# A change to a kernel

A Trainium2 kernel in raw Bass. Each change is traced through the code before it is run; then its result is given, and at the end why.

## The inputs

From the reference program:

~~~python
D_MODEL = 1024
BATCH = 1
SEQ = 256
DEPTH = 1
N_META = 16
MIX_WIDTH = D_MODEL
POOL_WIDTH = MIX_WIDTH // 2
POOL_WINDOWS = (2, 4, 8, 16)
N_POOL_GROUPS = 4
POOL_GROUP = POOL_WIDTH // N_POOL_GROUPS
GLA_HEADS = 4
GLA_VDIM = MIX_WIDTH - POOL_WIDTH
GLA_HEAD_V = GLA_VDIM // GLA_HEADS
GLA_KDIM = GLA_VDIM // 2
GLA_HEAD_K = GLA_KDIM // GLA_HEADS
GATE_RANK = 16
GATE_NORMALIZER = 16.0
CHUNK = 64
N_GROUPS = 4
EXPERTS_PER_GROUP = 4
N_EXPERTS = N_GROUPS * EXPERTS_PER_GROUP
TOP_K_IN_GROUP = 2
EXPERT_HIDDEN = D_MODEL // 4
EPS = 1e-6
IN_COLS = POOL_WIDTH + 2 * GLA_KDIM + 2 * GLA_VDIM + GATE_RANK
SPLIT_POINTS = (POOL_WIDTH,
                POOL_WIDTH + GLA_KDIM,
                POOL_WIDTH + 2 * GLA_KDIM,
                POOL_WIDTH + 2 * GLA_KDIM + GLA_VDIM,
                POOL_WIDTH + 2 * GLA_KDIM + 2 * GLA_VDIM)
DEPTH_2 = 2
GRID_W = 64
CTX_LEN = 256
HEAD_DIM = 64
MIX_WIDTH_2 = D_MODEL
A_HEADS = 6
A_KV = 2
A_WINDOW = 128
A_BLOCK = 128
def setup_inputs(seed=0):
    out = dict(first_inputs(seed))
    for name, value in second_inputs(seed + 1).items():
        if name != "x":
            out[name + "_2"] = value
    return out
def setup_inputs(seed=0):
    import zlib
    import numpy as np
    out = dict(_drawn_inputs(seed))
    spreads = {}
    factors = {'b_router_group': 6.407,
     'b_router_expert': 8.0,
     'b_ada_2': 2.781,
     'norm_ffn1_2': 8.0,
     'norm_mix_2': 8.0,
     'q_norm_glob_2': 8.0,
     'k_norm_glob_2': 8.0,
     'sink_win_2': 8.0,
     'rpb_nbr_2': 8.0,
     'norm_ffn2_2': 8.0,
     'norm_final_2': 2.821}
    for name, (base, spread) in spreads.items():
        noise = np.random.default_rng([zlib.crc32(name.encode()), seed]).standard_normal(out[name].shape)
        drawn = base * np.exp(spread * noise) if base else spread * noise
        out[name] = __import__('jax').numpy.asarray(drawn.astype(out[name].dtype))
    for name, factor in factors.items():
        out[name] = (out[name] * factor).astype(out[name].dtype)
    return out
~~~

## The kernel

This version passes the check below. Parts that the changes do not touch are left out, as marked.

~~~python
from contextlib import ExitStack
import numpy as np
import concourse.bass as bass
from concourse import mybir
ALU = mybir.AluOpType
ACT = mybir.ActivationFunctionType
F32 = mybir.dt.float32
F32R = mybir.dt.float32r
AX_X = mybir.AxisListType.X
P = 128
D = 1024
KD = D // P
N_META, SEQ, CTX = 16, 256, 256
# ... lines 14 to 20 stand in the diff
N_EXPERTS = N_GROUPS * PER_GROUP
HID = D // 4
# ... lines 23 to 28 left out
HD = 64
# ... lines 30 to 50 left out
def shape_constants():
    p = np.arange(P)
    base = np.zeros((P, 264), np.float32)
# ... lines 54 to 77 left out
    before = (p[:, None] < p[None, :]) / D
# ... lines 79 to 82 left out
    return base, att, np.concatenate([cnt, before, places], axis=1).astype(np.float32)
class Signal:
    def __init__(self, sem, base):
        self.sem, self.base = sem, base
# ... lines 87 to 91 left out
def program(nc, a, out):
    with ExitStack() as ctx:
# ... lines 94 to 96 left out
        def signal(role, total):
            if role not in counted:
                counted[role] = [sem(role), 0]
            s, base = counted[role]
# ... lines 101 to 117 left out
        h1 = sb("h1", [P, KD, T1])
# ... lines 119 to 124 left out
        base = sb("base", [P, 264])
# ... lines 126 to 144 left out
        ps = ctx.enter_context(nc.psum_tensor("ps", [P, 8, 512], F32))
        def carve(names, offset=0):
            at, got = start + offset, {}
            for name, shape, dt in names:
                size = 4 * int(np.prod(shape[1:]))
                got[name] = nc.alloc_sbuf_tensor_at(name, shape, dt, offset=at)
                at += (size + 31) // 32 * 32
            assert at - start <= region_bytes, (at - start, names)
# ... lines 153 to 168 stand in the diff
                    ("gated_up", [P, 2, HID], F32), ("hid", [P, 2, HID], F32), ("ut_hi", [P, 2, D], F32R),
                    ("ut_lo", [P, 2, D], F32R), ("place", [P, 2, SLOTS], F32R), ("place_t", [P, TILES, SEQ], F32R)])
        RT = carve([("table", [P, TABLE], F32)], 62464)
        RR = carve([("wr", [P, KD, 20], F32), ("wr_hi", [P, KD, 20], F32R), ("wr_lo", [P, KD, 20], F32R),
# ... lines 173 to 180 left out
        RQ = carve([("sq_rows", [P, KD, SEQ], F32)], 81920)
        R3 = carve([("hf_hi", [P, FFN_F, T2], F32R), ("hf_lo", [P, FFN_F, T2], F32R)])
        R4 = carve([("proj2", [P, PROJ2, T2], F32), ("k_sw", [P, 2, T2], F32), ("vt", [P, 5, 4, P], F32),
                    ("s", [P, 3, 2, T2], F32), ("pT", [P, 2, 2, T2], F32), ("bias_rev", [P, 2, C_HEADS * SEQ], F32),
                    ("att", [P, 1152], F32), ("sink", [P, A_HEADS], F32), ("neg_sink", [P, A_HEADS], F32),
                    ("st", [P, 4, 4, 4], F32)])
# ... lines 187 to 193 stand in the diff
        table = RT["table"]
        (wr, wr_hi, wr_lo, rb, lgT, lg, r4a, r4b, r4c, oh_g, r1a, r1b, r1c, pg, r16, oh1, prob, at4, slot, share, slot_inv,
         size4, rank4, key4, first4, pair16, of_rank, oh_r, rank32, split16, group_order) = RR.values()
# ... lines 197 to 310 left out
        ev = {k: sem("ev_" + k) for k in (
            "low_zero", "low_split", "low_sum", "low_out", "win_zero", "windows", "z_sum", "z_ln", "b_sum", "exps",
            "keys", "pooled_sum", "pooled_hi", "pooled_out", "o_inv", "o_spread", "gla_high", "sel_set", "chunk_turned", "chunk_rows", "scores", "scores_out", "causal",
            "o_sum", "o_out", "chunk_state", "state", "silu_r", "o_sq", "o_ms", "o_root", "sc_made", "r_split", "gla_out", "gated", "logits", "logits_out", "logits_turned", "g_shift", "g_exp",
            "out_left", "out_right", "fin_sq", "ctx_ms", "ctx_mean", "ctx_root", "ctx_rstd", "e_shift", "e_exp",
            "h_turned", "h_high", "h_low", "group_hot", "positions", "counts", "places", "order_known", "gathered", "x_high", "x_low",
# ... lines 317 to 324 left out
        for l in range(2):
            n = len(score_units(l))
            pairs = 16 if l == 0 else 8
            attn.append(dict(
# ... lines 329 to 331 left out
                bias=signal("at_bias", 1), scores=signal("at_scores", n), logits=signal("at_logits", n),
# ... lines 333 to 417 left out
               "l1_f1a": (27, 8, 9, 5, 2), "l1_f1b": (35, 1, 1, 1, 0)}
# ... lines 419 to 424 stand in the diff
        def ada_of_unit(ada, i):
# ... lines 426 to 446 left out
        def _(sp):
            def rows(dst, src, s):
                sp.dma_start(dst, src).then_inc(s, 16)
# ... lines 450 to 452 left out
            def unit(u, parts):
                before = raw_prior[u]
                if before is not None:
                    sp.wait_ge(hi_done.sem, before + 1)
                    sp.wait_ge(lo_done.sem, before + 1)
                for n, (dst, src) in enumerate(parts(eighths(u) if M0 <= u < M1 else raw[:, raw_of[u], :])):
                    sp.dma_start(dst, src).then_inc(ld_first if u == M0 and n < 2 else raw_full[raw_of[u]], 16)
# ... lines 460 to 496 left out
            sp.wait_ge(ev["low_zero"], 1)
            sp.dma_start(glr_raw[:, :, 0:16], a["w_in"][0].rearrange("(k p) n -> p k n", p=P)[:, :, 2048:2064]).then_inc(ld_small, 16)
            sp.dma_start(wgu[:, :], a["w_gate_up"][0]).then_inc(ld_small, 16)
            linear(st_in1, a["w_in"][0], 0, range(1, 3), IN1)
            sp.dma_start(poolw[:, :, :], a["pool_w"][0].rearrange("g c d -> c g d")).then_inc(ld_pool, 16)
            sp.dma_start(cnt[:, :, :], a["cnt"][:, 0:4 * T1].rearrange("p (g t) -> p g t", g=4)[:, :, T1 - 8:T1]).then_inc(ld_pool, 16)
            rows(ctx_rows[:, :, :], a["ctx_2"][0].rearrange("(t p) d -> p t d", p=P), ld_ctx)
            linear(st_in1, a["w_in"][0], 0, range(3, 8), IN1)
            def expert_units(i, group):
# ... lines 506 to 508 left out
                def up_half(j):
                    def parts(r):
                        r = by_eighths(r)
                        n = 2 if i == 0 and j == 0 else 4
                        return [(r[:, 2 * k + m:2 * k + 2 * n:2, :], of(a[w])[:, 4 * j + k:4 * j + k + n, :])
                                for k in range(0, 4, n) for m, w in enumerate(("w_expert_gate", "w_expert_up"))]
                    return parts
                def down_parts(r):
                    r = by_eighths(r)
                    v = a["w_expert_down"][0].rearrange("e (k p) (c n) -> p e k c n", p=P, n=HID)
                    v = v[:, bass.ds(group * PER_GROUP + i % PER_GROUP, 1), :, :, :].rearrange("p o k c n -> p (o k) c n")
                    return [(r[:, 4 * k:4 * k + 4, :], v[:, k, :, :]) for k in range(2)]
                return up_half(0), up_half(1), down_parts
            linear(st_out1, a["w_out"][0], 0)
            sp.wait_ge(ev["o_sum"], 4)
            sp.dma_start(table[:, :], a["cnt"][:, 4 * T1:4 * T1 + TABLE]).then_inc(ld_table, 16)
            sp.dma_start(wr[:, :, 0:4], a["w_router_group"][0].rearrange("(k p) n -> p k n", p=P)).then_inc(ld_router, 16)
            sp.dma_start(wr[:, :, 4:20], a["w_router_expert"][0].rearrange("(k p) n -> p k n", p=P)).then_inc(ld_router, 16)
            sp.dma_start(rb[:, 0:4], a["b_router_group"][0:1, :].to_broadcast([P, 4])).then_inc(ld_router, 16)
            sp.dma_start(rb[:, 4:20], a["b_router_expert"][0:1, :].to_broadcast([P, 16])).then_inc(ld_router, 16)
            sp.wait_ge(ev["order_known"], 1)
# ... lines 530 to 541 left out
            for l in range(2):
# ... lines 543 to 551 left out
                sp.wait_ge(acc_free.sem, L["q"]["g0"])
                sp.dma_start(att[:, :], a["att"]).then_inc(ld_att, 16)
                sp.dma_start(sink[:, :], a["sink_win_2"][l:l + 1, :].to_broadcast([P, A_HEADS])).then_inc(ld_att, 16)
                linear(L["kv"], a["w_in_2"][l], D, range(0, 3))
                for r in range(GRID_H):
# ... lines 557 to 559 left out
                    for h in range(C_HEADS):
                        src = bass.AP(rp.tensor, off + h * RPB_H * RPB_W, [[1, GRID_W], [RPB_W, GRID_H], [1, GRID_W]])
                        dst = bias_rev[p0:p0 + GRID_W, r // 2, SEQ * h:SEQ * h + SEQ]
                        sp.dma_start(dst.rearrange("p (r c) -> p r c", r=GRID_H), src).then_inc(ld_bias, 16)
# ... lines 564 to 566 left out
            for t in range(2):
                sp.wait_ge(ev["out_left"], t + 1)
                sp.wait_ge(ev["out_right"], t + 1)
                sp.dma_start(out[0, P * t:P * t + P, :], o_rows[:, t, :]).then_inc(st_out, 16)
            sp.wait_ge(st_out, 32)
        @block.scalar
        def _(act):
            chain = [0]
            def link(ins):
                chain[0] += 1
                ins.then_inc(act_chain.sem, 1)
                act.wait_ge(act_chain.sem, chain[0])
            def split_hi(u):
                if u >= N_UNITS:
                    return
                if u == M0:
                    act.wait_ge(unit_done.sem, w_prior[u] + 1)
                    act.wait_ge(ld_first, 32)
                    nc.scalar.copy(w_view(w_hi, u_hi, u)[:, 0:4, :], raw_view(u)[:, 0:4, :]).then_inc(ev["first_high"], 1)
                    act.wait_ge(raw_full[raw_of[u]], 32 * raw_count[u] + 32)
                    nc.scalar.copy(w_view(w_hi, u_hi, u)[:, 4:KD, :], raw_view(u)[:, 4:KD, :]).then_inc(hi_done.sem, 1)
# ... lines 588 to 593 left out
                nc.scalar.copy(w_view(w_hi, u_hi, u), raw_view(u)).then_inc(hi_done.sem, 1)
# ... lines 595 to 629 left out
            def plain_high_rows(nm, T, convert=None):
                n = norm_of[nm]
                act.wait_ge(n["ms"].sem, n["ms"].at(n["n_ms"]))
                if nm in BY_TOKENS:
                    nc.scalar.activation(tok_inv[:, 0, :], ps[:, 5, 0:2], ACT.Sqrt, bias=eps).then_inc(n["root"].sem, 1)
                else:
                    nc.scalar.activation(rstd[:, 0:T], ps[:, 5, 0:T], ACT.Sqrt, bias=eps).then_inc(n["root"].sem, 1)
                if convert is not None:
                    split_hi(convert)
                for k in range(KD):
                    act.wait_ge(n["w"].sem, n["w"].at(k + 1))
                    nc.scalar.copy(u_hi[:, k, 0:T], plain(k, T)).then_inc(n["hi"].sem, 1)
            def half_root(nm, q):
                n = norm_of[nm]
                act.wait_ge(n["ms"].sem, n["ms"].at(q + 1))
                nc.scalar.activation(tok_inv[:, q, :], ps[:, 5 + q, 0:2], ACT.Sqrt, bias=eps).then_inc(n["root"].sem, 1)
# ... lines 646 to 678 left out
            def high_rows(nm, t0, q, k0, k1):
                n, (c0, c1, v) = norm_of[nm], HALVES[nm][q]
                for k in range(k0, k1):
                    act.wait_ge(n["w"].sem, n["w"].at(KD * q + k + 1))
                    nc.scalar.activation(u_hi[:, k, c0:c1], scaled(q, k, c1 - c0), ACT.Identity,
                                         bias=mod[:, t0 + k, v:v + 1]).then_inc(n["hi"].sem, 1)
            def ffn_up(stg, sig, T, n_units, hi, ada, before_third=None):
                for n in range(n_units):
# ... lines 687 to 696 left out
                    nc.scalar.copy(hi[:, n, 0:T], tmp_b[:, n % 2, 0:T]).then_inc(sig["hi"].sem, 1)
# ... lines 698 to 710 left out
            for name, src in a["vec_src"]:
                r0, n = VEC[name]
                if name in ("q_norm", "k_norm"):
                    act.dma_start(vec_rows[r0:r0 + n, 0:HD], src).then_inc(ld_rows, 16)
                    act.dma_start(vec_rows[r0:r0 + n, HD:2 * HD], src).then_inc(ld_rows, 16)
# ... lines 716 to 733 left out
            nc.scalar.activation(rstd[:, 0:T1], ps[:, 5, 0:T1], ACT.Sqrt, bias=eps).then_inc(n0["root"].sem, 1)
            split_hi(1)
            act.wait_ge(ev["fin_sq"], 1)
            link(nc.scalar.activation(fin_eps[:, :], fin_eps[:, :], ACT.Sqrt, bias=eps))
# ... lines 738 to 745 stand in the diff
                for g in (g0, g0 + 1):
                    nc.scalar.activation(yp_hi[:, g, :], ps[:, bank, SEQ * (g - g0):SEQ * (g - g0) + SEQ], ACT.Identity,
                                         scale=vec[:, sc0 + g:sc0 + g + 1]).then_inc(ev["pooled_hi"], 1)
            def beside_in1(i):
                if i == 0:
                    act.wait_ge(ev["z_sum"], 1)
                    bg = VEC["b_gate"][0]
                    for t in range(2):
                        ins = nc.scalar.activation(lga[:, t, :], ps[:, 4 + t, 0:T1], ACT.Abs, bias=vec[:, bg + t:bg + t + 1])
                    link(ins)
                    link(nc.scalar.activation(lga[:, :, :], lga[:, :, :], ACT.Exp, scale=-1.0))
                    nc.scalar.activation(lga[:, :, :], lga[:, :, :], ACT.Ln, bias=one).then_inc(ev["z_ln"], 1)
# ... lines 758 to 776 stand in the diff
                    ada_load(0, 0, 1)
                if i == 6:
# ... lines 779 to 781 left out
                    nc.scalar.activation(proj1[:, 12:14, N_META:T1], proj1[:, 12:14, N_META:T1], ACT.Silu)
                if i == 7:
                    act.wait_ge(acc_free.sem, acc_free.at(8))
# ... lines 785 to 791 stand in the diff
            nc.scalar.activation(head_inv[:, :], ps[:, 4, 0:8], ACT.Sqrt, bias=eps).then_inc(ev["o_root"], 1)
            ada_load(0, 1, 0)
            for j in range(2):
                act.wait_ge(ev["gla_out"], j + 1)
                nc.scalar.copy(u_hi[:, 4 + 2 * j:6 + 2 * j, N_META:T1], oT[:, 2 * j:2 * j + 2, N_META:T1]).then_inc(ev["gla_high"], 1)
# ... lines 797 to 800 left out
            def turned_high(n):
                act.wait_ge(ev["h_turned"], n + 1)
                nc.scalar.copy(turned_piece(0, n), turned_sum(n)).then_inc(ev["h_high"], 1)
# ... lines 804 to 819 left out
            nc.scalar.activation(tok_inv[:, 0, :], ps[:, 5, 0:2], ACT.Sqrt, bias=eps).then_inc(n1["root"].sem, 1)
# ... lines 821 to 827 left out
            nc.scalar.activation(r4b[:, :, :], r4a[:, :, :], ACT.Exp).then_inc(ev["g_exp"], 1)
            act.wait_ge(ev["e_shift"], 1)
            nc.scalar.activation(prob[:, :, :], at4[:, :, :], ACT.Exp).then_inc(ev["e_exp"], 1)
            act.wait_ge(ev["ctx_ms"], 1)
            nc.scalar.copy(rstd[:, SEQ:T2], ps[:, 6, 0:SEQ]).then_inc(ev["ctx_mean"], 1)
# ... lines 833 to 841 left out
            nc.scalar.copy(place_t[:, :, :], ps[:, 5, :].rearrange("p (t q) -> p t q", t=2)).then_inc(ev["place_rows"], 1)
# ... lines 843 to 853 left out
            for v in range(VISITS):
# ... lines 855 to 887 left out
                if v == 7:
                    act.wait_ge(ev["ctx_mean"], 1)
                    nc.scalar.activation(rstd[:, SEQ:T2], rstd[:, SEQ:T2], ACT.Sqrt, bias=eps).then_inc(ev["ctx_root"], 1)
# ... lines 891 to 894 left out
            for k in range(KD):
# ... lines 896 to 898 left out
                nc.scalar.activation(square_row(k), h1[:, k, N_META:T1], ACT.Square, scale=fin_eps[:, k:k + 1]).then_inc(n0["sq"].sem, 1)
            act.wait_ge(ev["fin_means"], KD)
            nc.scalar.activation(tok_inv[:, 1, :], ps[:, 4:6, 0:1].rearrange("p t o -> p (t o)"), ACT.Sqrt,
                                 bias=eps_sq[:, :]).then_inc(n0["root"].sem, 1)
            high_rows("l0a", 0, 1, 0, KD)
            for k in range(KD):
                nc.scalar.activation(sq_rows[:, k, :], h1[:, k, N_META:T1], ACT.Square).then_inc(e1["sq"].sem, 1)
            def first_block_root():
                act.wait_ge(e1["ms"].sem, e1["ms"].at(1))
                nc.scalar.activation(rstd[:, 0:SEQ], ps[:, 5, 0:SEQ], ACT.Sqrt, bias=eps).then_inc(e1["root"].sem, 1)
            def next_two(stg):
                return [u for u in (stg["u0"] + stg["units"], stg["u0"] + stg["units"] + 1)]
            def out_row(n):
                k = n // 2 - 1
                if n % 2 == 0 and k >= 0:
                    w = VEC["final2"][0] + k
                    nc.scalar.activation(h1[:, k, 0:SEQ], h2[:, k, 0:SEQ], ACT.Identity,
                                         scale=vec[:, w:w + 1]).then_inc(norm_of["end2"]["w"].sem, 1)
            for l in range(2):
# ... lines 918 to 937 left out
                def pre_work(i):
# ... lines 939 to 967 left out
                    if i in (2, 3):
# ... lines 969 to 971 left out
                        nc.scalar.copy(k_sw[HD:P, w, :], proj2[0:HD, t, :]).then_inc(A["k_sw"].sem, 1)
                linear(L["kv"], behind=pre_work, keep_last=1, units=4)
                N = len(A["units"])
                def exps(i):
# ... lines 976 to 980 left out
                    for h in range(2):
                        for q, (c0, c1) in enumerate(queries_of(t)):
                            e = h * nq + q
                            ins = nc.scalar.activation(s[:, x, h, c0:c1], ps[:, b + h, c0:c1], ACT.Exp,
                                                       bias=st[:, i % 4, 1, e:e + 1], accum_out=st[:, i % 4, 2, e:e + 1])
# ... lines 986 to 1029 left out
            nc.scalar.activation(row_inv[:, :], ps[:, 4:6, 0:1].rearrange("p t o -> p (t o)"), ACT.Sqrt,
                                 bias=eps).then_inc(n["root"].sem, 1)
            act.wait_ge(turned.sem, turned.at(11))
            act.wait_ge(n["rstd"].sem, n["rstd"].at(1))
            for t in range(2):
                nc.scalar.activation(o_rows[:, t, 0:512], ps[:, OUT_BANKS[t][0], :], ACT.Identity,
                                     scale=row_inv[:, t:t + 1]).then_inc(ev["out_left"], 1)
        @block.vector
        def _(dve):
            chain = [0]
            def link(ins):
                chain[0] += 1
                ins.then_inc(dve_chain.sem, 1)
                dve.wait_ge(dve_chain.sem, chain[0])
            tt, ts, stt = nc.vector.tensor_tensor, nc.vector.tensor_scalar, nc.vector.scalar_tensor_tensor
            def split_lo(u):
                if u >= N_UNITS:
                    return
                low, full, high = w_view(w_lo, u_lo, u), raw_view(u), w_view(w_hi, u_hi, u)
                if u == M0:
                    dve.wait_ge(ev["first_high"], 1)
                    tt(low[:, 0:4, :], full[:, 0:4, :], high[:, 0:4, :].bitcast(F32), ALU.subtract).then_inc(ev["first_low"], 1)
                    dve.wait_ge(hi_done.sem, u + 1)
                    tt(low[:, 4:KD, :], full[:, 4:KD, :], high[:, 4:KD, :].bitcast(F32), ALU.subtract).then_inc(lo_done.sem, 1)
                    return
                dve.wait_ge(hi_done.sem, u + 1)
                tt(low, full, high.bitcast(F32), ALU.subtract).then_inc(lo_done.sem, 1)
# ... lines 1057 to 1282 left out
            tt(glr_lo[:, :, :], glr_raw[:, :, :], glr_hi[:, :, :].bitcast(F32), ALU.subtract).then_inc(ev["low_split"], 1)
            dve.wait_ge(mix1["rstd"].sem, mix1["rstd"].at(1))
            def gates_of_chunks():
                dve.wait_ge(ev["z_ln"], 1)
                bg = VEC["b_gate"][0]
                for t in range(2):
                    ins = ts(lgb[:, t, :], ps[:, 4 + t, 0:T1], vec[:, bg + t:bg + t + 1], 0.0, ALU.add, ALU.min)
                link(ins)
# ... lines 1291 to 1300 stand in the diff
                           in1=proj1[:, g, N_META:T1], op0=ALU.mult, op1=ALU.subtract)
# ... lines 1302 to 1310 left out
            def long_windows(part):
                if part == 0:
                    dve.wait_ge(acc_free.sem, acc_free.at(6))
                    link(nc.vector.tensor_copy(win_a[:, 2:4, PAD:n_win], proj1[:, 2:4, :]))
                    link(tt(win_b[:, 2:4, 1:n_win], win_a[:, 2:4, 1:n_win], win_a[:, 2:4, 0:n_win - 1], ALU.add))
                    link(tt(win_a[:, 2:4, 3:n_win], win_b[:, 2:4, 3:n_win], win_b[:, 2:4, 1:n_win - 2], ALU.add))
                else:
                    link(tt(win_b[:, 2:4, 7:n_win], win_a[:, 2:4, 7:n_win], win_a[:, 2:4, 3:n_win - 4], ALU.add))
                    link(tt(win_a[:, 3:4, 15:n_win], win_b[:, 3:4, 15:n_win], win_b[:, 3:4, 7:n_win - 8], ALU.add))
                    window_end(win_b, 2)
                    window_end(win_a, 3).then_inc(ev["windows"], 1)
# ... lines 1322 to 1334 stand in the diff
                sc0 = VEC["pool_scale"][0]
                for g in (g0, g0 + 1):
                    dve.wait_ge(ev["pooled_hi"], g0 + 2)
                    stt(out=yp_lo[:, g, :], in0=ps[:, bank, SEQ * (g - g0):SEQ * (g - g0) + SEQ],
                        scalar=vec[:, sc0 + g:sc0 + g + 1], in1=yp_hi[:, g, :].bitcast(F32), op0=ALU.mult,
# ... lines 1340 to 1366 stand in the diff
                nc.vector.tensor_copy(h2[:, 2 * b:2 * b + 2, SEQ:T2], ps[:, 6 + b % 2, :].rearrange("p (k t) -> p k t", k=2)
                                      ).then_inc(rows_out.sem, 1)
            def to_proj1(i, acc):
                m = 2 * IN1[i]
                by_token = rstd[:, 0:T1].rearrange("p (o t) -> p o t", o=1).to_broadcast([P, 2, T1])
                return tt(proj1[:, m:m + 2, :], acc[:, :, 0:T1], by_token, ALU.mult)
            for i in range(8):
                dve.wait_ge(unit_done.sem, st_in1["u0"] + i + 1)
                to_proj1(i, ps[:, 2 * ((st_in1["g0"] + i) % 2):2 * ((st_in1["g0"] + i) % 2) + 2, :]).then_inc(acc_free.sem, 1)
                if i == 0:
# ... lines 1377 to 1383 stand in the diff
                    context(0)
# ... lines 1385 to 1391 left out
                if i == 3:
                    keys()
                    pooled_low(0, 6)
                if i == 5:
# ... lines 1396 to 1420 stand in the diff
            dve.wait_ge(ev["o_root"], 1)
# ... lines 1422 to 1429 left out
            for j in range(2):
                dve.wait_ge(ev["gla_high"], j + 1)
                tt(u_lo[:, 4 + 2 * j:6 + 2 * j, N_META:T1], oT[:, 2 * j:2 * j + 2, N_META:T1],
                   u_hi[:, 4 + 2 * j:6 + 2 * j, N_META:T1].bitcast(F32), ALU.subtract).then_inc(y_ready[0].sem, 4)
# ... lines 1434 to 1452 left out
            for i in range(4):
# ... lines 1454 to 1459 left out
                if i == 3:
                    dve.wait_ge(acc_free.sem, acc_free.at(end_of(st_out1)))
                    for k in (KD - 2, KD - 1):
                        dve.wait_ge(n1["summed"].sem, n1["summed"].at(k - 1))
                        tt(tmp_b[:, k % 2, 0:SEQ], h1[:, k, N_META:T1], h1[:, k, N_META:T1], ALU.mult).then_inc(n1["sq"].sem, 1)
# ... lines 1465 to 1643 left out
            for k in range(KD):
                dve.wait_ge(ev["row_sums"], k + 1)
                tt(h1[:, k, N_META:T1], row_sum(k), h1[:, k, N_META:T1], ALU.add).then_inc(acc_free.sem, 1)
# ... lines 1647 to 1666 left out
            for l in range(2):
# ... lines 1668 to 1724 left out
                def logits(i):
# ... lines 1726 to 1734 left out
                    if t is not None and kind(2 * j) == "C":
                        dve.wait_ge(A["bias"].sem, A["bias"].at(1))
# ... lines 1737 to 1745 left out
                    else:
                        ts(low, top, -1.0, None, ALU.mult).then_inc(A["logits"].sem, 1)
# ... lines 1748 to 1805 left out
        def _(pool):
            chain = [0]
            def link(ins):
                chain[0] += 1
                ins.then_inc(pool_chain.sem, 1)
                pool.wait_ge(pool_chain.sem, chain[0])
# ... lines 1812 to 1829 left out
            nc.gpsimd.memset(glr_raw[:, :, :], 0.0).then_inc(ev["low_zero"], 1)
            nc.gpsimd.memset(qz[:, :, :], 0.0)
# ... lines 1832 to 1841 stand in the diff
            link(tt(sq_sum[:, 0:SEQ], sq_rows[:, 0, :], sq_rows[:, 1, :], ALU.add))
# ... lines 1843 to 1848 left out
            for l in range(2):
# ... lines 1850 to 1855 left out
                tt(by_head, by_head, nbr_mask.rearrange("p (o k) -> p o k", o=1).to_broadcast([P, 2 * C_HEADS, SEQ]),
                   ALU.add).then_inc(A["bias"].sem, 1)
# ... lines 1858 to 1868 left out
        def _(pe):
            mm = nc.tensor.matmul
            def turn(dst, src, n):
                return nc.tensor.transpose(dst, src, ident[0:n, 0:n])
# ... lines 1873 to 2113 left out
            def pooled(g0, bank):
                pe.wait_ge(ev["windows"], g0 // 2 + 1)
# ... lines 2116 to 2122 stand in the diff
                ins.then_inc(ev["pooled_sum"], 1)
            def turn_chunk(n):
                c0, L = CHUNKS[n]
                b = 4 + 2 * (n % 2)
                if n == 0:
                    pe.wait_ge(ev["keys"], 1)
# ... lines 2129 to 2145 stand in the diff
                    ins = mm(ps[:, 6, P * h:P * h + P], k_tok[0:L, n, P * (h // 2):P * (h // 2) + P],
                             v_tok[0:L, n, P * h:P * h + P], start=True, stop=True)
                ins.then_inc(ev["chunk_state"], 1)
            def scores_step(n):
# ... lines 2150 to 2175 stand in the diff
                if (i, part) == (1, 1):
                    turn_context(0)
                    turn_context(1)
                if (i, part) == (2, 1):
                    turn_context(2)
                    turn_context(3)
# ... lines 2182 to 2207 stand in the diff
                if i == 0:
# ... lines 2209 to 2211 left out
                for part, (t, k0) in enumerate(((0, 0), (0, 4), (1, 0), (1, 4))):
# ... lines 2213 to 2218 left out
            def out1_part(i, t, k0, k1):
                rows = rows_of(yp_hi, yp_lo, k0, k1 - k0, SEQ) if k1 <= 4 else rows_of(u_hi, u_lo, k0, k1 - k0, SEQ, N_META)
                return products(ps[:, 2 * ((g + i) % 2) + t, 0:SEQ], (u + i) % 2, [linear_cols(t, k) for k in range(k0, k1)],
                                rows, SEQ, k0 == 0, k1 == KD)
# ... lines 2223 to 2229 stand in the diff
            pe.wait_ge(ev["sel_set"], 1)
            pe.wait_ge(ev["o_sq"], 1)
            for h in range(4):
                for t in range(2):
                    a = N_META + P * t
# ... lines 2235 to 2485 left out
            for l in range(2):
# ... lines 2487 to 2570 left out
                def values(i):
                    j, t = A["units"][i]
                    p, x = pair_index(l, i), i % 2
                    pe.wait_ge(A["pt_first"].sem, A["pt_first"].at(i + 1))
                    pe.wait_ge(A["pt_second"].sem, A["pt_second"].at(i + 1))
                    if p >= 2 and t != 1:
                        pe.wait_ge(A["ylo"].sem, A["ylo"].at(p - 1))
                    n, k0, c0 = (SEQ, 2, 0) if t is None else (P, 0, P * t)
                    kts = T2 // n
                    for k in range(kts):
                        for h in range(2):
                            ins = mm(ps[HD * h:HD * h + HD, 6 + p % 2, c0:c0 + n], value_cols(2 * j + h, k0 + k),
                                     pT[:, x, h, n * k:n * k + n], start=(k == 0), stop=(k == kts - 1))
                    if pair_done(l, i):
                        ins.then_inc(A["o"].sem, 1)
# ... lines 2586 to 2685 left out
~~~

## The check

Each version is built for the chip and then run in the instruction-level simulator with its race detector on. The run must end, and the outputs must be finite and agree with the reference within bounds. A version can fail by a data race, a semaphore race, a deadlock, NaN or inf, wrong values, a read of memory that it has not written, or a refusal by the build. The simulator fills memory that was never written with NaN and refuses most reads of bytes that still belong to an earlier tile.

## Change 1, to the kernel above

~~~diff
--- before.py
+++ after.py
@@ -14,7 +14,8 @@
 T1 = N_META + SEQ
 T2 = SEQ + CTX
 EPS = 1e-6
-CHUNKS = [(0, N_META)] + [(N_META + 64 * n, 64) for n in range(SEQ // 64)]
+PIECES = [(0, N_META)] + [(N_META + 64 * n, 64) for n in range(SEQ // 64)]
+CHUNKS = [(0, N_META)] + [(N_META + 128 * n, 128) for n in range(SEQ // 128)]
 WINDOWS = (2, 4, 8, 16)
 PAD = 16
 N_GROUPS, PER_GROUP = 4, 4
@@ -153,16 +154,17 @@
             return got
         R0 = carve([("x_rows", [P, 2, D], F32), ("meta_rows", [N_META, D], F32),
                     ("vec_rows", [VEC_ROWS, P], F32), ("bada_rows", [72, 2, P], F32)])
-        R1 = carve([("proj1", [P, 16, T1], F32), ("v_tok", [64, 5, 512], F32), ("glr_raw", [P, KD, P], F32),
+        R1 = carve([("proj1", [P, 16, T1], F32), ("v_tok", [P, 3, 512], F32), ("glr_raw", [P, KD, P], F32),
                     ("glr_hi", [P, KD, P], F32R),
                     ("glr_lo", [P, KD, P], F32R), ("glr", [P, T1], F32), ("wgu", [16, 256], F32),
                     ("win_a", [P, 4, PAD + T1], F32), ("win_b", [P, 4, PAD + T1], F32), ("cnt", [P, 4, 8], F32),
                     ("poolw", [P, 4, P], F32), ("lga", [P, 2, T1], F32), ("lgb", [P, 2, T1], F32),
                     ("qz", [P, 4, T1], F32), ("kt", [P, 2, T1], F32), ("kend", [P, 2, T1], F32),
-                    ("k_tok", [64, 5, 256], F32), ("sT", [64, 2, 4, 64], F32),
-                    ("S", [P, 4, P], F32), ("ctx_rows", [P, 2, D], F32)])
-        RG = carve([("g_pad", [P, 16, T1], F32), ("v_pad", [64, 5, 512], F32), ("oT", [P, 4, T1], F32)])
-        RP = carve([("g_pad2", [P, 16, T1], F32), ("v_pad2", [64, 5, 512], F32), ("o_pad", [P, 4, T1], F32),
+                    ("k_tok", [P, 2, 256], F32), ("sT", [P, 2, 4, P], F32),
+                    ("S", [P, 2, 4, P], F32), ("ctx_rows", [P, 2, D], F32), ("ends", [P, 2, 4], F32),
+                    ("neg_end", [P, 2, 2], F32), ("both_ends", [P, 2], F32), ("next_end", [P, 2], F32)])
+        RG = carve([("g_pad", [P, 16, T1], F32), ("v_pad", [P, 3, 512], F32), ("oT", [P, 4, T1], F32)])
+        RP = carve([("g_pad2", [P, 16, T1], F32), ("v_pad2", [P, 3, 512], F32), ("o_pad", [P, 4, T1], F32),
                     ("yp_hi", [P, 4, SEQ], F32R), ("yp_lo", [P, 4, SEQ], F32R)])
         RM = carve([("x_hi", [P, KD, SLOTS], F32R), ("x_lo", [P, KD, SLOTS], F32R), ("raw3", [P, KD, HID], F32),
                     ("raw4", [P, KD, HID], F32), ("ht_hi", [P, 2, 2, P], F32R), ("ht_lo", [P, 2, 2, P], F32R),
@@ -187,7 +189,7 @@
         RO = carve([("o_rows", [P, 2, D], F32)])
         x_rows, meta_rows, vec_rows, bada_rows = R0.values()
         (proj1, v_tok, glr_raw, glr_hi, glr_lo, glr, wgu, win_a, win_b, cnt, poolw, lga, lgb, qz, kt, kend, k_tok,
-         sT, S, ctx_rows) = R1.values()
+         sT, S, ctx_rows, ends, neg_end, both_ends, next_end) = R1.values()
         oT = RG["oT"]
         yp_hi, yp_lo = RP["yp_hi"], RP["yp_lo"]
         x_hi, x_lo, raw3, raw4, ht_hi, ht_lo, gated_up, hid, ut_hi, ut_lo, place, place_t = RM.values()
@@ -419,6 +421,8 @@
         CONTEXT_ROOT = 9
         MOE_QUARTERS = (5, 6, 8, 10, 13, 14, 15, 16)
         VISIT_LOADS = {1: (7, 8), 2: (9, 10), 3: (11, 12), 4: (13,), 5: (14,), 6: (15,)}
+        def by_pieces(x):
+            return x[:, :, N_META:T1].rearrange("p t (m j) -> p t m j", j=64)
         ADA_LINEAR = {"q": (15, 1, 4), None: (0, 0, 1)}
         def ada_rows(j):
             return (0,) if j >= ADA_CHUNKS + 10 else (0, 1)
@@ -738,8 +742,10 @@
             def chunk_rows(n):
                 act.wait_ge(ev["chunk_turned"], n + 1)
                 L, b = CHUNKS[n][1], 4 + 2 * (n % 2)
-                nc.scalar.copy(v_tok[0:L, n, :], ps[0:L, b, :])
-                nc.scalar.copy(k_tok[0:L, n, :], ps[0:L, b + 1, 0:256]).then_inc(ev["chunk_rows"], 1)
+                ins = nc.scalar.copy(v_tok[0:L, n, :], ps[0:L, b, :])
+                if n < 2:
+                    ins = nc.scalar.copy(k_tok[0:L, n, :], ps[0:L, b + 1, 0:256])
+                ins.then_inc(ev["chunk_rows"], 1)
             def pooled_high(g0, bank):
                 act.wait_ge(ev["pooled_sum"], g0 // 2 + 1)
                 sc0 = VEC["pool_scale"][0]
@@ -758,19 +764,29 @@
                 if i == 2:
                     act.wait_ge(ev["b_sum"], 1)
                     for t in range(2):
-                        for c0, n in CHUNKS:
-                            ins = nc.scalar.activation(kend[:, t, c0:c0 + n], lgb[:, t, c0:c0 + n], ACT.Exp, scale=-1.0,
-                                                       bias=lgb[:, t, c0 + n - 1:c0 + n])
+                        for n, (c0, L) in enumerate(PIECES[0:3]):
+                            last = both_ends[:, t:t + 1] if n == 1 else lgb[:, t, c0 + L - 1:c0 + L]
+                            ins = nc.scalar.activation(kend[:, t, c0:c0 + L], lgb[:, t, c0:c0 + L], ACT.Exp, scale=-1.0, bias=last)
                     ins.then_inc(ev["exps"], 1)
-                    nc.scalar.activation(kt[:, :, :], lgb[:, :, :], ACT.Exp, scale=-1.0).then_inc(ev["exps"], 1)
-                    nc.scalar.activation(lga[:, :, :], lgb[:, :, :], ACT.Exp).then_inc(ev["exps"], 1)
+                    for t in range(2):
+                        for c0, L in PIECES[1::2]:
+                            nc.scalar.activation(kt[:, t, c0:c0 + L], lgb[:, t, c0:c0 + L], ACT.Exp, scale=-1.0,
+                                                 bias=lgb[:, t, c0 + L - 1:c0 + L])
+                    for m in (1, 3):
+                        ins = nc.scalar.activation(by_pieces(kt)[:, :, m, :], by_pieces(lgb)[:, :, m, :], ACT.Exp, scale=-1.0)
+                    ins.then_inc(ev["exps"], 1)
+                    for t in range(2):
+                        for n, (c0, L) in enumerate(PIECES[1::2]):
+                            nc.scalar.activation(lga[:, t, c0:c0 + L], lgb[:, t, c0:c0 + L], ACT.Exp, bias=neg_end[:, t, n:n + 1])
+                    for m in (1, 3):
+                        nc.scalar.activation(by_pieces(lga)[:, :, m, :], by_pieces(lgb)[:, :, m, :], ACT.Exp)
+                    nc.scalar.activation(ends[:, :, :], by_pieces(lgb)[:, :, :, 63], ACT.Exp).then_inc(ev["exps"], 1)
                 if i == 3:
                     pooled_high(0, 6)
                 if i == 4:
-                    for n in range(4):
+                    for n in range(3):
                         chunk_rows(n)
                 if i == 5:
-                    chunk_rows(4)
                     nc.scalar.activation(sc_c[:, :, 0], vec[:, 0:8], ACT.Silu)
                     nc.scalar.activation(sc_c[:, :, 1], vec[:, 8:16], ACT.Silu).then_inc(ev["sc_made"], 1)
                     ada_load(0, 0, 0)
@@ -785,7 +801,7 @@
                     nc.scalar.activation(proj1[:, 14:16, N_META:T1], proj1[:, 14:16, N_META:T1], ACT.Silu).then_inc(ev["silu_r"], 1)
                     ada_load(0, 0, 3)
             linear(st_in1, behind=beside_in1)
-            act.wait_ge(ev["o_out"], 4)
+            act.wait_ge(ev["o_out"], 2)
             nc.scalar.activation(proj1[:, 0:4, N_META:T1], oT[:, :, N_META:T1], ACT.Square).then_inc(ev["o_sq"], 1)
             nc.scalar.activation(root_one[:, :], one, ACT.Sqrt)
             act.wait_ge(ev["o_ms"], 1)
@@ -1291,10 +1307,14 @@
                 link(tt(lga[:, :, :], lgb[:, :, :], lga[:, :, :], ALU.subtract))
                 link(ts(lga[:, :, :], lga[:, :, :], 1.0 / 16.0, None, ALU.mult))
                 for t in range(2):
-                    for c0, L in CHUNKS:
+                    for c0, L in PIECES:
                         ins = nc.vector.tensor_tensor_scan(lgb[:, t, c0:c0 + L], one.to_broadcast([P, L]),
                                                            lga[:, t, c0:c0 + L], 0.0, ALU.mult, ALU.add)
-                ins.then_inc(ev["b_sum"], 1)
+                link(ins)
+                last = by_pieces(lgb)
+                for n in range(2):
+                    ts(neg_end[:, :, n], last[:, :, 2 * n, 63], -1.0, None, ALU.mult)
+                tt(both_ends[:, :], last[:, :, 0, 63], last[:, :, 1, 63], ALU.add).then_inc(ev["b_sum"], 1)
             n_win = PAD + T1
             def window_end(w, g):
                 return stt(out=w[:, g, PAD + N_META:n_win], in0=w[:, g, PAD + N_META:n_win], scalar=cnt[:, g, 7:8],
@@ -1322,13 +1342,14 @@
             def keys():
                 dve.wait_ge(ev["exps"], 1)
                 dve.wait_ge(acc_free.sem, acc_free.at(3))
-                tt(kend[:, :, :], kend[:, :, :], proj1[:, 6:8, :], ALU.mult).then_inc(ev["keys"], 1)
+                tt(kend[:, :, 0:N_META + P], kend[:, :, 0:N_META + P], proj1[:, 6:8, 0:N_META + P], ALU.mult).then_inc(ev["keys"], 1)
                 dve.wait_ge(ev["exps"], 2)
-                tt(kt[:, :, :], kt[:, :, :], proj1[:, 6:8, :], ALU.mult)
+                tt(kt[:, :, N_META:T1], kt[:, :, N_META:T1], proj1[:, 6:8, N_META:T1], ALU.mult)
                 dve.wait_ge(ev["exps"], 3)
+                tt(next_end[:, :], ends[:, :, 1], ends[:, :, 2], ALU.mult)
                 for h in range(4):
                     o, t = HD * (h % 2), h // 2
-                    ins = stt(out=qz[o:o + HD, h, :], in0=proj1[o:o + HD, 4 + t, :], scalar=HD ** -0.5, in1=lga[o:o + HD, t, :],
+                    ins = stt(out=qz[o:o + HD, h, N_META:T1], in0=proj1[o:o + HD, 4 + t, N_META:T1], scalar=HD ** -0.5, in1=lga[o:o + HD, t, N_META:T1],
                               op0=ALU.mult, op1=ALU.mult)
                 ins.then_inc(ev["keys"], 1)
             def pooled_low(g0, bank):
@@ -1340,27 +1361,26 @@
                         op1=ALU.subtract).then_inc(ev["pooled_out"], 1)
             def chunk_state(n):
                 dve.wait_ge(ev["chunk_state"], n + 1)
-                c0, L = CHUNKS[n]
                 d = ps[:, 6, :].rearrange("p (h v) -> p h v", h=4)
                 if n == 0:
-                    ins = nc.vector.tensor_copy(S[:, :, :], d)
+                    for t in range(2):
+                        ins = ts(S[:, 0, 2 * t:2 * t + 2, :], d[:, 2 * t:2 * t + 2, :], ends[:, t, 0:1], None, ALU.mult)
                 else:
-                    dve.wait_ge(ev["state"], n)
-                    dve.wait_ge(ev["o_sum"], n)
-                    for h in range(4):
-                        ins = stt(out=S[:, h, :], in0=S[:, h, :], scalar=lga[:, h // 2, c0 + L - 1:c0 + L], in1=d[:, h, :],
-                                  op0=ALU.mult, op1=ALU.add)
+                    for t in range(2):
+                        ins = ts(S[:, 1, 2 * t:2 * t + 2, :], d[:, 2 * t:2 * t + 2, :], ends[:, t, 2:3], None, ALU.mult)
+                    link(ins)
+                    for t in range(2):
+                        ins = stt(out=S[:, 1, 2 * t:2 * t + 2, :], in0=S[:, 0, 2 * t:2 * t + 2, :], scalar=next_end[:, t:t + 1],
+                                  in1=S[:, 1, 2 * t:2 * t + 2, :], op0=ALU.mult, op1=ALU.add)
                 ins.then_inc(ev["state"], 1)
             def chunk_scores(n):
                 dve.wait_ge(ev["scores"], n)
-                if n >= 3:
-                    dve.wait_ge(ev["o_sum"], n - 2)
-                nc.vector.tensor_copy(sT[:, n % 2, :, :], ps[0:64, 7, 0:256].rearrange("p (h c) -> p h c", h=4)
+                nc.vector.tensor_copy(sT[:, n % 2, :, :], ps[:, 7, :].rearrange("p (h c) -> p h c", h=4)
                                       ).then_inc(ev["scores_out"], 1)
             def chunk_out(n):
                 dve.wait_ge(ev["o_sum"], n)
                 c0, L = CHUNKS[n]
-                nc.vector.tensor_copy(oT[:, :, c0:c0 + L], ps[:, 5, 0:256].rearrange("p (h c) -> p h c", h=4)
+                nc.vector.tensor_copy(oT[:, :, c0:c0 + L], ps[:, 5, :].rearrange("p (h c) -> p h c", h=4)
                                       ).then_inc(ev["o_out"], 1)
             def context(b):
                 dve.wait_ge(turned.sem, turned.at(7 + b))
@@ -1377,7 +1397,8 @@
                     split_lo(1)
                     dve.wait_ge(ev["low_sum"], 1)
                     tt(glr[:, :], ps[:, 4, 0:T1], rstd[:, 0:T1], ALU.mult).then_inc(ev["low_out"], 1)
-                split_lo(i + 2)
+                if i != 6:
+                    split_lo(i + 2)
                 if i == 0:
                     nc.vector.reduce_sum(fold[:, :].rearrange("p (c j) -> p c j", j=32),
                                          ident.rearrange("p (o a j) -> p o j a", o=1, j=32).to_broadcast([P, 4, 32, 4]), AX_X)
@@ -1396,25 +1417,20 @@
                     chunk_state(0)
                     chunk_scores(1)
                     long_windows(0)
+                    chunk_state(1)
                 if i == 6:
+                    long_windows(1)
                     chunk_out(1)
+                    split_lo(i + 2)
                     chunk_scores(2)
-                    chunk_state(1)
-                    long_windows(1)
                     dve.wait_ge(ev["sc_made"], 1)
                     ada_quarter(0, 0)
-                    chunk_out(2)
-                    chunk_scores(3)
-                    chunk_state(2)
+                    pooled_low(2, 4)
                     ada_quarter(0, 1)
-                    chunk_out(3)
-                    pooled_low(2, 4)
-                    chunk_scores(4)
-                    chunk_state(3)
-            chunk_out(4)
+            chunk_out(2)
             dve.wait_ge(ev["silu_r"], 1)
             gw = VEC["gla_norm"][0]
-            dve.wait_ge(ev["o_out"], 4)
+            dve.wait_ge(ev["o_out"], 2)
             stt(out=proj1[:, 12:16, N_META:T1], in0=oT[:, :, N_META:T1], scalar=vec[:, gw:gw + 1], in1=proj1[:, 12:16, N_META:T1],
                 op0=ALU.mult, op1=ALU.mult).then_inc(ev["gated"], 1)
             ada_quarter(0, 2)
@@ -1832,10 +1848,10 @@
             link(nc.gpsimd.memset(sel[:, :, :], 0.0))
             nc.gpsimd.memset(sel[:, :, :].rearrange("p a b -> p (a b)")[:, 0:16:5], 1.0 / P).then_inc(ev["sel_set"], 1)
             nc.gpsimd.memset(win_a[:, :, 0:PAD], 0.0).then_inc(ev["win_zero"], 1)
-            for n in range(1, 5):
+            for n in range(1, 3):
                 pool.wait_ge(ev["scores_out"], n)
                 nc.gpsimd.affine_select(out=sT[:, n % 2, :, :], in_=sT[:, n % 2, :, :], compare_op=ALU.is_ge, fill=0.0,
-                                        base=0, pattern=[[0, 4], [1, 64]], channel_multiplier=-1).then_inc(ev["causal"], 1)
+                                        base=0, pattern=[[0, 4], [1, P]], channel_multiplier=-1).then_inc(ev["causal"], 1)
             square_sums("ffn1", SEQ)
             e1 = norm_of["end1"]
             pool.wait_ge(e1["sq"].sem, e1["sq"].at(2))
@@ -2116,7 +2132,7 @@
                 if g0 == 0:
                     pe.wait_ge(rows_out.sem, rows_out.at(12))
                 else:
-                    pe.wait_ge(ev["chunk_rows"], 5)
+                    pe.wait_ge(ev["chunk_rows"], 3)
                 for g, w in ((g0, win_b), (g0 + 1, win_a)):
                     ins = mm(ps[:, bank, SEQ * (g - g0):SEQ * (g - g0) + SEQ], poolw[:, g, :], w[:, g, PAD + N_META:PAD + T1],
                              start=True, stop=True)
@@ -2129,17 +2145,18 @@
                     pe.wait_ge(acc_free.sem, acc_free.at(5))
                 if n == 1:
                     pe.wait_ge(ev["pooled_out"], 2)
-                if n >= 2:
-                    pe.wait_ge(ev["chunk_rows"], n - 1)
+                if n == 2:
+                    pe.wait_ge(ev["chunk_rows"], 1)
                 for h in range(4):
-                    turn(ps[0:L, b, P * h:P * h + P], proj1[:, 8 + h, c0:c0 + L], P)
-                for t in range(2):
-                    ins = turn(ps[0:L, b + 1, P * t:P * t + P], kend[:, t, c0:c0 + L], P)
+                    ins = turn(ps[0:L, b, P * h:P * h + P], proj1[:, 8 + h, c0:c0 + L], P)
+                if n < 2:
+                    for t in range(2):
+                        ins = turn(ps[0:L, b + 1, P * t:P * t + P], kend[:, t, c0:c0 + L], P)
                 ins.then_inc(ev["chunk_turned"], 1)
             def state_step(n):
                 L = CHUNKS[n][1]
                 if n == 0:
-                    pe.wait_ge(ev["chunk_rows"], 4)
+                    pe.wait_ge(ev["chunk_rows"], 2)
                 else:
                     pe.wait_ge(ev["state"], n)
                 for h in range(4):
@@ -2150,26 +2167,27 @@
                 c0, L = CHUNKS[n]
                 if n == 1:
                     pe.wait_ge(ev["keys"], 2)
-                    pe.wait_ge(ev["chunk_rows"], 4)
+                    pe.wait_ge(ev["chunk_rows"], 2)
                 else:
                     pe.wait_ge(ev["scores_out"], n - 1)
                 for h in range(4):
-                    ins = mm(ps[0:L, 7, HD * h:HD * h + L], kt[:, h // 2, c0:c0 + L], qz[:, h, c0:c0 + L],
+                    ins = mm(ps[0:L, 7, L * h:L * h + L], kt[:, h // 2, c0:c0 + L], qz[:, h, c0:c0 + L],
                              start=True, stop=True)
                 ins.then_inc(ev["scores"], 1)
-            def out_step(n):
+            def out_step(n, h0, h1):
                 c0, L = CHUNKS[n]
-                pe.wait_ge(ev["causal"], n)
-                pe.wait_ge(ev["state"], n)
-                if n == 1:
-                    pe.wait_ge(ev["chunk_rows"], 5)
-                else:
-                    pe.wait_ge(ev["o_out"], n - 1)
-                for h in range(4):
-                    mm(ps[:, 5, HD * h:HD * h + L], v_tok[0:L, n, P * h:P * h + P], sT[0:L, n % 2, h, 0:L],
+                if h0 == 0:
+                    pe.wait_ge(ev["causal"], n)
+                    pe.wait_ge(ev["state"], n)
+                    pe.wait_ge(ev["chunk_rows"], n + 1)
+                    if n == 2:
+                        pe.wait_ge(ev["o_out"], 1)
+                for h in range(h0, h1):
+                    mm(ps[:, 5, L * h:L * h + L], v_tok[0:L, n, P * h:P * h + P], sT[0:L, n % 2, h, 0:L],
                        start=True, stop=False)
-                    ins = mm(ps[:, 5, HD * h:HD * h + L], S[:, h, :], qz[:, h, c0:c0 + L], start=False, stop=True)
-                ins.then_inc(ev["o_sum"], 1)
+                    ins = mm(ps[:, 5, L * h:L * h + L], S[:, n - 1, h, :], qz[:, h, c0:c0 + L], start=False, stop=True)
+                if h1 == 4:
+                    ins.then_inc(ev["o_sum"], 1)
             def beside_in1(i, part):
                 if (i, part) == (1, 0):
                     decay_logits()
@@ -2182,26 +2200,24 @@
                 if (i, part) == (4, 0):
                     pe.wait_ge(ld_pool, 32)
                     pooled(0, 6)
-                if i == 5:
+                if i == 5 and part < 3:
                     turn_chunk(part)
                 if (i, part) == (6, 0):
-                    turn_chunk(4)
+                    state_step(0)
                 if (i, part) == (6, 1):
-                    state_step(0)
                     scores_step(1)
+                if (i, part) == (6, 2):
+                    state_step(1)
                 if (i, part) == (6, 3):
-                    out_step(1)
-                    state_step(1)
+                    out_step(1, 0, 2)
+                if (i, part) == (7, 0):
+                    out_step(1, 2, 4)
+                if (i, part) == (7, 1):
                     scores_step(2)
-                if (i, part) == (7, 1):
-                    out_step(2)
-                    state_step(2)
-                    scores_step(3)
+                if (i, part) == (7, 2):
                     pooled(2, 4)
                 if (i, part) == (7, 3):
-                    out_step(3)
-                    state_step(3)
-                    scores_step(4)
+                    out_step(2, 0, 2)
             for i in range(8):
                 u, g = st_in1["u0"] + i, st_in1["g0"] + i
                 begin(u, g)
@@ -2223,7 +2239,7 @@
             begin(u, g)
             pe.wait_ge(ev["pooled_out"], 4)
             out1_part(0, 0, 0, 4)
-            out_step(4)
+            out_step(2, 2, 4)
             out1_part(0, 1, 0, 4)
             begin(u + 1, g + 1)
             out1_part(1, 0, 0, 4)
~~~

### Trace

1. The hunks in order.
 - Constants: the old `CHUNKS` becomes `PIECES` (16, 64 x 4); the new `CHUNKS` is (0,16), (16,128), (144,128).
 - R1, RG, RP: `v_tok`, `k_tok`, `sT`, `S` reshaped; `ends`, `neg_end`, `both_ends`, `next_end` added.
 - `by_pieces` helper added.
 - ACT: `chunk_rows` copies, three groups of `exps`, rows for three chunks, `o_out` wait 4 to 2.
 - DVE: scans by piece, `keys`, `chunk_state` into S[:,0] and S[:,1], `chunk_scores` bank 7, `chunk_out` bank 5, and the unit 5 to 7 order.
 - Pool: two `affine_select` trips.
 - PE: `pooled`, `turn_chunk`, `state_step`, `scores_step`, `out_step` split by heads, new schedule.

2. Space. Bytes per partition: `v_tok` 10240 to 6144, `k_tok` 5120 to 2048, `sT` 2048 to 4096, `S` 2048 to 4096. The four small tiles take 32 bytes each after rounding, 128 in all. R1 shrinks by 2944 bytes. Does `oT` still lie where it did relative to its neighbours? `v_pad` shrinks with `v_tok`, so `oT` (4352 bytes) still covers `glr_raw` (4096) and 256 bytes of `glr_hi`, and `yp_lo` still ends 256 bytes into `glr`. The overlay keeps its shape.

3. Gate data. Are the new bias tiles written before ACT reads them? `link(ins)` after ten scans makes `lgb` complete. `neg_end` columns 0 and 1 take -lgb at the ends of pieces 1 and 3. `both_ends` comes last and carries `.then_inc(ev["b_sum"], 1)`; DVE is in order. ACT waits `b_sum` 1. `kend` covers columns 0:144 in three pieces, with bias b64(end) for columns 80:144 and the sum of both ends for 16:80. `keys` multiplies exactly 0:144, so there is no unwritten read.

4. Decay algebra. Chunk (16,128) has halves A and B. `kt` is exp(endA-b) in A and exp(-b) in B; `lga` is exp(b-endA) in A and exp(b) in B. Query B with key A gives exp(bB+endA-bA), which is right; AA and BB are right too. Queries against the state need exp(b) in A: qz holds exp(b-endA), so the state must carry exp(endA). `S[:,0]` is d times `ends[:,t,0]`, which does that. In B, exp(bB) times exp(endA) is also right. For chunk 2, S0 times ends1*ends2 plus d1*ends2 gives that same form. The values hold.

5. PE banks. `turn_chunk(0)` fills banks 4 and 5, chunk 1 fills 6 and 7, chunk 2 only bank 4 after `chunk_rows` 1. Can scores hit bank 7 while ACT reads `k_tok`? `scores_step(1)` waits `chunk_rows` 2, so that is closed. One score tile is 4 x 128 = 512 fp32, one bank. `out_step(1,0,2)` waits causal 1, state 1, `chunk_rows` 2; bank 5 was read by `chunk_rows(0)`. `out_step(2,0,2)` waits `o_out` 1, after the copy of bank 5. `state_step(1)` waits `state` 1 before rewriting bank 6.

6. Accumulation in bank 5. Each head issues start and then non-start before the next head's start. By the Trainium skill on PSUM, first_mm clears bits over the bank but not data, and no group stays open across heads. The interleaved `products` use other banks. Nothing is lost.

7. DVE order. Unit 5: chunk_state(0), chunk_scores(1), long_windows(0), chunk_state(1). The last waits `chunk_state` 2, raised at PE (6,2). Does PE need DVE to get there? Low weights for unit 7 were split at i = 5 before this, and unit 6 at i = 4. PE at (6,2) needs `state` 1, which DVE has given. Unit 6: `chunk_out(1)` waits `o_sum` 1, raised at (7,0), whose weights are ready; `split_lo(8)` follows. `chunk_scores(2)` waits (7,1), and causal 2 follows before (7,3). There is no cycle here. `link` separates the ts and stt on S[:,1].

8. Counts per semaphore, new version. `chunk_turned` 3, waited to 3. `chunk_rows` 3, waited to 3. `scores` 2 and `scores_out` 2; Pool waits 1 and 2. `state` 2, `o_out` 2. `o_sum`: increments occur only with `if h1 == 4: ins.then_inc(ev["o_sum"], 1)`. The calls are (1,0,2) none, (1,2,4) one, (2,0,2) none, (2,2,4) one. The total is 2.

9. Who waits on `o_sum`? DVE `chunk_out(1)` and `chunk_out(2)` wait 1 and 2. Is there any other reader? In the SP block, after `linear(st_out1, a["w_out"][0], 0)`, stands `sp.wait_ge(ev["o_sum"], 4)`. No hunk lies between 428 and 738, where the SP block stands, so the line remains. The old code raised `o_sum` in `out_step` 1 to 4, total 4, and met it; the old count agrees exactly with no other incrementer.

10. Consequence. After `out_step(2,2,4)` the semaphore holds 2 and stays there. SP sits at >= 4. Behind it in program order come the load of `table`, the four `ld_router` loads of `wr` and `rb`, the `order_known` wait, later weights and the store of `out`. The router needs `wr`, and its logits precede `order_known`, so PE, ACT and DVE stall on the missing loads too. No other queue raises `o_sum`.

11. Could a race be met before that? The riskiest spots are bank 4 in `pooled(2,4)`, closed by `pe.wait_ge(ev["chunk_rows"], 3)`, and the `kt` rewrite, closed by `exps` 2 before DVE multiplies. The `table` load at 62464 never issues, so it cannot collide with R1.

12. Weighing. The printed steps give sound values and ordered buffers, while one unchanged SP wait demands 4 from a semaphore that can reach only 2. This holds on every schedule. The forecast is a run that stops with SP waiting for ever on `o_sum`.

Verdict before the run: it deadlocks (chance of passing: 3 in 100).

### Result

The version deadlocked.

~~~text
DeadlockException: Deadlock detected!
simulate(): machine quiescent with 22 timeline(s) still parked — deadlock:
  core 0 I-1543: parked on SemWait { wait: SyncWait { sync_type: semaphore, id: 200, ant_name: Some("ev_h_turned"), wait_mode: sem_ge_imm, wait_value: Some(3), wait_reg: None }, receive_overhead_ns: 8 }
  core 0 I-200: parked on SemWait { wait: SyncWait { sync_type: semaphore, id: 174, ant_name: Some("ev_o_sum"), wait_mode: sem_ge_imm, wait_value: Some(4), wait_reg: None }, receive_overhead_ns: 0 }
  core 0 I-4243: parked on SemWait { wait: SyncWait { sync_type: semaphore, id: 126, ant_name: Some("ld_router"), wait_mode: sem_ge_imm, wait_value: Some(64), wait_reg: None }, receive_overhead_ns: 7 }
[cut]
~~~

## Trying a fix

Steps 8 to 10 found this fault. Core 0 I-200, on `ev_o_sum` with `wait_value: Some(4)`, is the SP line `sp.wait_ge(ev["o_sum"], 4)`, while two chunks raise only 2. I-4243, on `ld_router` for 64, waits for loads behind that line.

~~~diff
--- before.py
+++ after.py
@@ -525,5 +525,5 @@
                 return up_half(0), up_half(1), down_parts
             linear(st_out1, a["w_out"][0], 0)
-            sp.wait_ge(ev["o_sum"], 4)
+            sp.wait_ge(ev["o_sum"], 2)
             sp.dma_start(table[:, :], a["cnt"][:, 4 * T1:4 * T1 + TABLE]).then_inc(ld_table, 16)
             sp.dma_start(wr[:, :, 0:4], a["w_router_group"][0].rearrange("(k p) n -> p k n", p=P)).then_inc(ld_router, 16)
~~~

The second increment comes from the last product of `out_step(2, 2, 4)`, so SP still holds `table` and the router loads until the last reads of `sT` and `S`. `table` at 62464 now starts in `k_tok`, whose reads in `state_step` come earlier in PE order. The reads of `ends` and `next_end` precede `state` 2, which `out_step` awaits. The risk left is a later wait in left-out lines, or values the deadlock hid. That risk looks small. Chance of passing: 89 in 100.

The patched version passed the check.

The run confirms that SP gets past `o_sum` and that the outputs agree with the reference; the patched version was not run on a chip. The patch cures the fault: the loads still follow the last output step, and the larger chunks and the rest of the change are kept. The size `TABLE` and the places of `wr` and `rb` stand in left-out lines, so only the passing run vouches for everything that these loads overlay. No printed line shows another place to mend. No run tested the change's other hunks one at a time.

## Why change 1 failed

The rule comes from the code and the run: a `wait_ge` above the total of all increments is never met. Before the change, `out_step` ran for chunks 1 to 4 and raised `o_sum` once each, so the same wait was met and held the `table` load behind the last output step. A chip would hang too, since the Trainium skill's page on debugging hangs lists unsatisfiable semaphore waits as a cause; not run.

The trace in hindsight. The forecast of a deadlock was right, and steps 8 and 9 decided it. The recount agrees, as do the 2944 bytes of step 2. Step 2's finding on the overlay covers RG and RP alone: `table` keeps its offset of 62464, which fell in `kt` before the change and falls in `k_tok` after it. Step 5 misnames one access: ACT reads bank 7 and writes `k_tok`, and the wait that the step names does order this before the scores. Step 10's remark that the router's logits precede `order_known` rests on left-out lines; the wait on `ld_router` supports the stall. Step 11 cleared the `table` load only because it never issues, which says nothing of the patched version; there the wait for 2 orders it after the last output step. The passing run, which differs only in that number, supports the algebra, bank and ordering findings of steps 3 to 7 within the check.

To carry over. When a change alters how often a semaphore is raised, for instance by cutting the number of chunks or moving an increment under a condition, recount that semaphore's final value and compare it with every wait on it, including waits in engine blocks that the diff does not touch.
